# A change to a kernel

A Trainium2 kernel in raw Bass. Each change is traced through the code before it is run; then its result is given, and at the end why.

## The inputs

From the reference program:

~~~python
D_MODEL = 1024
BATCH = 1
SEQ = 512
DEPTH = 1
CHUNK = 64
HEAD_DIM = 64
D_A = 384
HEADS_A = D_A // HEAD_DIM
D_B = 256
HEADS_B = D_B // HEAD_DIM
D_C = 384
HEADS_C = D_C // HEAD_DIM
D_MIX = D_A + D_B + D_C
IN_COLS = 2 * D_A + 3 * D_B + 2 * D_C
CONV_A_WIDTH = 31
CONV_B_WIDTH = 3
SG_BLOCK = 128
PEER_HEADS = 8
D_KEY = 256
N_KEYS = 128
N_EXPERTS = N_KEYS * N_KEYS
TOPK = 16
PEER_BLOCK = 128
PLE_DIM = 256
EPS = 1e-6
D_MIX_2 = D_MODEL
SB_HEADS = 8
SB_HEAD_DIM = 64
SB_WIDTH = SB_HEADS * SB_HEAD_DIM
POOL_WINDOWS = (2, 4, 8, 16)
POOL_GROUPS = len(POOL_WINDOWS)
POOL_WIDTH = D_MIX_2 - SB_WIDTH
POOL_GROUP_DIM = POOL_WIDTH // POOL_GROUPS
IN_PROJ_COLS = 3 * SB_WIDTH + POOL_WIDTH
Q_BLOCK = 128
N_MEM = 256
MEM_HEADS = 4
MEM_HEAD_DIM = D_MODEL // MEM_HEADS
N_EXPERTS_2 = 32
TOP_K = 4
D_FF = D_MODEL
SWIGLU_LIMIT = 7.0
SWIGLU_ALPHA = 1.702
MOE_BLOCK = 128
RMS_EPS = 1e-5
_drawn_inputs = setup_inputs
def setup_inputs(seed=0):
    out = dict(first_inputs(seed))
    for name, value in second_inputs(seed + 1).items():
        if name != "x":
            out[name + "_2"] = value
    return out
def setup_inputs(seed=0):
    import zlib
    import numpy as np
    out = dict(_drawn_inputs(seed))
    spreads = {}
    factors = {'ln_c_b': 2.682,
     'g_mem_q_2': 2.695,
     'b_expert_in_2': 8.0,
     'b_expert_out_2': 8.0,
     'ln_a_b': 2.706,
     'g_ple': 2.695,
     'g_ffn': 3.083}
    for name, (base, spread) in spreads.items():
        noise = np.random.default_rng([zlib.crc32(name.encode()), seed]).standard_normal(out[name].shape)
        drawn = base * np.exp(spread * noise) if base else spread * noise
        out[name] = jnp.asarray(drawn.astype(out[name].dtype))
    for name, factor in factors.items():
        out[name] = (out[name] * factor).astype(out[name].dtype)
    return out
~~~

## The kernel

This version passes the check below. Parts that the changes do not touch are left out, as marked.

~~~python
from contextlib import ExitStack
from itertools import chain
import numpy as np
import concourse.bass as bass
from concourse import mybir
ALU = mybir.AluOpType
ACT = mybir.ActivationFunctionType
F32 = mybir.dt.float32
BF16 = mybir.dt.bfloat16
F16 = mybir.dt.float16
I32 = mybir.dt.int32
U32 = mybir.dt.uint32
AX = mybir.AxisListType.X
P = 128
S = 512
D = 1024
NT = S // P
KD = D // P
NC = 512
D_A, D_B, D_C = 384, 256, 384
TA, TB, TC = D_A // P, D_B // P, D_C // P
# ... lines 22 to 25 left out
PH = 8
NK = 128
TOPK = 16
# ... lines 29 to 40 left out
CHUNK = 4096
# ... lines 42 to 97 left out
def build(nc, t, out):
    ctx = ExitStack()
    with ctx:
        def sb(name, shape, dt=F32):
            return ctx.enter_context(nc.sbuf_tensor(name, shape, dt))
        def sem(name):
            return ctx.enter_context(nc.semaphore(name))
        arena = sb("arena", [P, 9 * CHUNK])
        wring = [arena[:, i * CHUNK:(i + 1) * CHUNK] for i in range(4)]
        tok = arena[:, 4 * CHUNK:5 * CHUNK].rearrange("p (t d) -> p t d", t=NT)
# ... lines 108 to 115 left out
        bank = ctx.enter_context(nc.psum_tensor("banks", [P, 8, NC], F32))
        def const(name, lo=0, hi=None):
            o, w = _C[name]
            return cst[:, o + lo:o + (w if hi is None else hi)]
        def param(name, lo=0, hi=None):
# ... lines 121 to 123 left out
        xn_dram = nc.dram_tensor("ffn_rows", (S, D), F32).ap()
        moe_dram = nc.dram_tensor("moe_rows", (S, D), F32).ap()
        y_dram = nc.dram_tensor("expert_rows", (OVER_AT + NBO * 64, D), F32).ap()
# ... lines 127 to 137 left out
        def steps(eng, labels):
            s = Steps(at[eng], labels)
            at[eng] = s.end()
            return s
        def cols(w, lo, n=NC, k=KD):
# ... lines 143 to 149 left out
        nth = [place[0:i + 1].count(place[i]) for i in range(len(chunks))]
# ... lines 151 to 158 left out
        def over(x, n, p=P):
            return x.rearrange("p (g o) -> p g o", o=1).to_broadcast([p, x.shape[1], n])
# ... lines 161 to 214 left out
        def region(lo, n):
            return X[:, lo:lo + n]
# ... lines 217 to 236 left out
        VAL, GATE, BG, CG, XB, U = 0, TA, 2 * TA, 2 * TA + TB, 2 * TA + 2 * TB, 2 * TA + 3 * TB
# ... lines 238 to 325 left out
        rows = region(0, NT * D).rearrange("p (t d) -> p t d", t=NT)
# ... lines 327 to 453 left out
        def mixer_tensor(eng):
# ... lines 455 to 468 left out
            def mix(i):
                for tt in range(NT):
                    for half in range(2):
                        hd = 2 * i + half
# ... lines 473 to 492 left out
            for c in range(TA):
                nc.tensor.matmul(bank[:, 4 + c, 0:S - P], const("bones"), zT[:, GATE + c, OTHERS], start=True, stop=True).then_inc(pe_done, 1)
        def mixer_gpsimd(eng):
# ... lines 496 to 504 left out
            dst = [zT[:, CG:CG + TB, :], zT[:, XB:XB + TB, :], yb_t]
            for k in range(WB):
                for c in range(TB):
                    w = param("conv_b_w", c * WB + k, c * WB + k + 1)
                    eng.tensor_scalar(dst[k][:, c, :], yb_in[:, c, k:k + S], w, None, ALU.mult).then_inc(pool_done, 1)
            for k in range(1, WB):
                for c in range(TB):
# ... lines 512 to 514 left out
                    eng.tensor_tensor(dst[0][:, c, :], dst[0][:, c, :], dst[k][:, c, :], ALU.add).then_inc(pool_done, 1)
            for c in range(TB):
                eng.wait_ge(pool_done, mixer_po["s", WB - 1, c])
                eng.tensor_tensor(mixT[:, TA + c, :], dst[0][:, c, :], zT[:, BG + c, :], ALU.mult).then_inc(pool_done, 1)
# ... lines 519 to 524 stand in the diff
        Q_PAIRS = [(1, 0, 1), (3, 1, 1), (5, 2, 1), (7, 3, 1), (9, 4, 1), (11, 5, 1), (13, 8, 0), (14, 9, 0), (15, 6, 1), (17, 7, 1),
                   (19, 10, 0), (20, 11, 0), (21, 8, 1), (23, 9, 1), (25, 12, 0), (26, 13, 0), (27, 10, 1), (29, 14, 0), (30, 15, 0),
# ... lines 527 to 529 left out
        def ends_block(c):
            return max(i for i, (g, _, _) in enumerate(STEPS_Q) if g // 4 == c) + 1
# ... lines 532 to 537 left out
        ki = region(o + 32, 2 * TOPK).bitcast(U32).rearrange("p (two k) -> p two k", two=2)
        kf = region(o + 64, 2 * TOPK).rearrange("p (two k) -> p two k", two=2)
        cv = region(o + 96, TOPK)
        ci = region(o + 112, TOPK).bitcast(U32)
        cq = region(o + 128, 2 * TOPK).bitcast(U32)
        cf = region(o + 160, 2 * TOPK)
# ... lines 544 to 551 stand in the diff
        iota16 = const("iota", 0, TOPK).rearrange("p (o i) -> p o i", o=1).to_broadcast([P, 2 * TOPK, TOPK])
# ... lines 553 to 566 stand in the diff
                return nc.vector.max(v[:, 0:8], src)
            if i == 1:
                return nc.vector.max_index(ix[:, 0:8], v[:, 0:8], src)
            if i == 2:
                return nc.vector.match_replace(src, v[:, 0:8], src, LOWEST)
            if i == 3:
# ... lines 573 to 584 stand in the diff
        at["top"] = 0
        TOP = {}
# ... lines 587 to 599 stand in the diff
        def steps_by(n):
# ... lines 601 to 614 stand in the diff
        gelu_done = sem("gelu_done")
        acts_done = sem("acts_done")
        diag_done = sem("diag_done")
        row_added = sem("row_added")
        h_added = sem("h_added")
# ... lines 620 to 633 left out
        sum_bank = [0, 2, 0, 0]
# ... lines 635 to 637 left out
        for i, (pair, _, rest) in enumerate(Q_PAIRS):
# ... lines 639 to 659 left out
        def split_biases(eng):
# ... lines 661 to 667 left out
            eng.wait_ge(pool_done, po["mid"])
            eng.tensor_tensor(B, B, bh, ALU.subtract).then_inc(pool_done, 1)
# ... lines 670 to 685 stand in the diff
        W = 2 * P
        MU = KD * W
        TILES = [(0, 1), (2,), (3,)]
        PASSES = len(TILES)
# ... lines 690 to 711 left out
        for j, unit in enumerate(unit_order):
# ... lines 713 to 727 left out
        WS = [len(x) * P for x in TILES]
# ... lines 729 to 747 left out
        WIDTH = [[W, P], [P, P, P], [P, P, P, P]]
# ... lines 749 to 895 left out
        mid_pe, mid_act, mid_dve, mid_pool = sem("mid_pe"), sem("mid_act"), sem("mid_dve"), sem("mid_pool")
# ... lines 897 to 940 left out
        class Aside:
            def __init__(self, work):
                self.work = work
                self.due = next(work, None)
            def upto(self, pair):
                while self.due is not None and self.due <= pair:
                    self.due = next(self.work, None)
            def rest(self):
                while self.due is not None:
                    self.due = next(self.work, None)
# ... lines 951 to 957 left out
        def due_of(name, s):
            return T[late_pass(s) if name in ("o2", "n3", "mq", "ma") else s].get(name, 256)
        def unit_due(name, s, u, j=1):
# ... lines 961 to 967 stand in the diff
        pT_in = sem("pT_in")
        wpool_in = sem("wpool_in")
        moe_rows_out = sem("moe_rows_out")
        searched = {}
# ... lines 972 to 977 stand in the diff
            return [x[:, i, :] for i in tiles_of(s)]
        def mid_square(eng, name, s, src, junk, ready, eps_col):
            c, n = norm_col(name, s), len(TILES[s])
            yield due_of(name, s)
            for i in range(n):
                for w in ready[i]:
                    eng.wait_ge(*w)
                nc.scalar.activation(junk[i], src[i], ACT.Square, accum_out=stat[:, c + i:c + i + 1])\
                  .then_inc(mid_act, did("act", (name + "q", s, i)))
            eng.wait_ge(*when("act", (name + "q", s, n - 1)))
            nc.scalar.activation(stat[:, c + n:c + 2 * n], stat[:, c:c + n], ACT.Sqrt, scale=1.0 / D, bias=const("eps", eps_col, eps_col + 1))\
              .then_inc(mid_act, did("act", (name + "d", s)))
# ... lines 990 to 1027 left out
        def product(eng, name, s, u, src, by_token, ready):
            use, unit = (name, s, u), (name, late_pass(s) if name in ("o2", "mq", "mo") else s, u)
            b = None
            width = W if by_token else WS[s]
            for j in range(len(TILES[s]) if by_token else 2):
                if j == 0 or len(TILES[s]) > 1:
                    yield unit_due(name, s, u, j)
                if j == 0:
                    for w in ready:
                        eng.wait_ge(*w)
                    eng.wait_ge(unit_in[unit_at[unit][0]], unit_at[unit][1])
                    b = begin(eng, use)
                w = unit_view(unit)
                for k in range(KD):
                    dst = bank[:, b, j * width:(j + 1) * width]
# ... lines 1043 to 1054 left out
        def mid_sp(sp):
# ... lines 1056 to 1059 left out
            def token_side(s):
                lo = TILES[s][0] * P
                sp.dma_start(pT[s], t["p_T"].rearrange("(k p) s -> p k s", p=P)[:, :, lo:lo + WS[s]]).then_inc(pT_in, 16)
            def store_rows(s):
                for i, tt in enumerate(TILES[s]):
                    sp.wait_ge(*when("dve", ("n4s", s, i)))
                    sp.dma_start(moe_dram[tt * P:(tt + 1) * P, :], rows2[s][:, i, :]).then_inc(moe_rows_out, 16)
            gains(t["g_final"].rearrange("(o d) -> o d", o=1))
# ... lines 1068 to 1073 stand in the diff
                    sp.wait_ge(*when("pe", read_last(unit_before[unit])))
                else:
                    sp.wait_ge(row_added, NT * GK)
                    sp.wait_ge(dot_done, NT * GK)
# ... lines 1078 to 1088 stand in the diff
                if unit == ("pg", s, 1) and s:
                    sp.wait_ge(*when("pe", ("pool", s - 1, 3)))
                    token_side(s)
                if unit == ("in2", LAST, 7):
# ... lines 1093 to 1117 left out
        def mid_gpsimd(eng, s):
# ... lines 1119 to 1122 left out
            if s == 0:
                eng.wait_ge(top, all_searched)
# ... lines 1125 to 1131 left out
            for g, win in enumerate(WINS):
                src = uT[s][:, g, :]
                step_ = 1
                for i in range(g + 1):
                    steps_ += 1
                    yield due + steps_ // 2
                    dst = pl[s][i % 2]
                    lo = 2 * step_ - 1
# ... lines 1140 to 1143 left out
                    src = dst
# ... lines 1145 to 1147 left out
                dst = pooled[s][:, g, :]
# ... lines 1149 to 1168 left out
        def kv_act(eng):
            junk = region(8192, 2 * D)
            yield from mid_square(eng, "nm", 0, mem_row, [of_k(junk[:, i * D:(i + 1) * D], 4) for i in range(2)],
                                  [[(mem_in, 16 * TM), (s_done, N_Q)], []], 1)
            for u in range(8):
                yield unit_due("kv", 0, u) + 1
                eng.wait_ge(*when("pe", ("kv", 0, u)))
                dst = kmT[:, 2 * u:2 * u + 2, :] if u < 4 else vm[:, :, (u - 4) * W:(u - 3) * W]
# ... lines 1177 to 1187 left out
        def early_pe(eng, s):
# ... lines 1189 to 1215 left out
            def sums_of(g):
# ... lines 1217 to 1219 left out
                for at_ in range(2):
                    for i in range(n):
                        for j in range(i, n):
                            dst = bank_part(s, b, at_, i)[:, WIDTH[s][i] - WIDTH[s][j]:]
# ... lines 1224 to 1226 left out
            def result_of(g):
# ... lines 1228 to 1230 left out
                for i in range(n):
                    for at_, hd in enumerate((2 * g, 2 * g + 1)):
                        r = hd % 2 * HD
                        lo = WS[s] - WIDTH[s][i]
# ... lines 1235 to 1284 left out
            for ks in (range(4, KD), range(4)):
# ... lines 1286 to 1288 left out
                for u in range(4):
                    unit = ("o2", s, u)
# ... lines 1291 to 1298 left out
        def scores_pe(eng, s):
            for j in range(2 * len(TILES[s])):
# ... lines 1301 to 1305 left out
                for e in range(2):
                    hd = 2 * hh + e
# ... lines 1308 to 1311 left out
        def turned_prob_pe(eng, s):
            for hd in range(MH):
# ... lines 1314 to 1317 left out
                for mt in range(TM):
                    for i in tiles_of(s):
                        lo = mt * WS[s] + i * P
# ... lines 1321 to 1362 left out
                yield from product(eng, "mo", s, u, xT_[s], True, ready)
            yield from mid_turn(eng, "n4", s, row_part(rows2[s]))
# ... lines 1365 to 1371 stand in the diff
                    eng.wait_ge(dot_done, 2 * GK)
                eng.wait_ge(*when("pe", ("pg", s, u)))
                nc.scalar.activation(gates2[s][:, :, u * W:(u + 1) * W], by_rows(("pg", s, u)), ACT.Tanh, scale=0.5)\
                  .then_inc(mid_act, did("act", ("pg", s, u)))
            yield from mid_square(eng, "f", s, hs, junk, [[when("dve", ("ha", s, i))] for i in tiles_of(s)], 0)
            yield from mid_square(eng, "n2", s, hs, junk, [[when("dve", ("fs", s, i))] for i in tiles_of(s)], 1)
            for u in range(8):
                yield unit_due("in2", s, u) + 1
                if u == 0 and s == 0:
                    eng.wait_ge(top, searched[2])
# ... lines 1382 to 1385 left out
                dst = (q2[s][:, 2 * u:2 * u + 2, :] if u < 2 else Ks[s][:, 2 * u - 4:2 * u - 2, :] if u < 4
# ... lines 1387 to 1389 left out
            def softplus(g):
# ... lines 1391 to 1398 left out
                nc.scalar.activation(x, x, ACT.Ln, bias=const("ones", 0, 1)).then_inc(mid_act, did("act", ("ln", s, g)))
# ... lines 1400 to 1458 left out
        def copies_act(eng, kind, s):
            for k in (1, 3):
                yield due_of("ma", s) + (5 if kind == "pt" else 7) + k // 2
                eng.wait_ge(*when("pe", (kind, s, k)))
                dst = (nT if kind == "pt" else xT_)[s][:, 2 * k:2 * k + 2, :]
# ... lines 1464 to 1487 left out
        def add_unit(eng, s, use):
            eng.wait_ge(*when("pe", use))
            hv = h[:, TILES[s][0]:TILES[s][-1] + 1, use[2] * W:(use[2] + 1) * W]
            nc.vector.tensor_tensor(hv, hv, by_rows(use), ALU.add).then_inc(mid_dve, did("dve", use))
        def early_dve(eng, s):
            hs, rows_ = rows_of_h(s), each_row(rows1[s], s)
            yield from mid_scale(eng, "n1", s, hs, rows_, False)
            yield from mid_turned(eng, "n1", s, param("g_ple"), nT[s])
            for i in tiles_of(s):
                yield due_of("e", s) + 1
                for n in range(2):
                    eng.wait_ge(*when("pe", ("e", s, i, n)))
                    if i == 0 and n == 0:
                        eng.wait_ge(*when("act", ("pg", s, 3)))
# ... lines 1502 to 1526 left out
                nc.vector.tensor_tensor(diagonals(s, x), diagonals(s, x), below(s), ALU.mult).then_inc(mid_dve, did("dve", ("mk", s, g)))
            def exponents(g):
                x, z, a = wt[s][g % len(wt[s])], zs[s][g % len(zs[s])], sp_[s][g % len(sp_[s])]
                eng.wait_ge(*when("dve", ("mk", s, g)))
                if g >= len(wt[s]):
                    eng.wait_ge(*when("pe", ("o", s, g - len(wt[s]))))
                nc.vector.tensor_tensor(x, z, a, ALU.subtract).then_inc(mid_dve, did("dve", ("t1", s, g)))
                eng.wait_ge(*when("dve", ("t1", s, g)))
# ... lines 1535 to 1555 left out
            if s == 0:
                eng.wait_ge(top, all_searched)
# ... lines 1558 to 1605 left out
        def copies_dve(eng, kind, s):
            for k in (0, 2):
                yield due_of("ma", s) + (5 if kind == "pt" else 7) + k // 2
                eng.wait_ge(*when("pe", (kind, s, k)))
                dst = (nT if kind == "pt" else xT_)[s][:, 2 * k:2 * k + 2, :]
# ... lines 1611 to 1650 left out
        with nc.Block() as block:
            @block.sync
            def _(sp):
                mixer_sync(sp)
                sp.wait_ge(dve_done, projection.dv["scale", NT - 1])
                sp.dma_start(xn_dram[P:S, :].rearrange("(t p) d -> p t d", p=P), rows[:, 1:NT, :]).then_inc(rows_out, 16)
                for c in range(2):
# ... lines 1658 to 1665 stand in the diff
                mixer_gpsimd(eng)
                between = Aside(chain(mid_gpsimd(eng, 0), mid_gpsimd(eng, 1)))
# ... lines 1668 to 1675 stand in the diff
                            eng.wait_ge(pe_done, projection.pe["p", 3, 0])
                        elif place_of[n] in (2, 3, 5):
                            eng.wait_ge(pe_done, projection.pe["p", 3, 1])
                        elif place_of[n] in (6, 7):
                            eng.wait_ge(q_done, ends_block(2))
                        elif place_of[n] == 8:
                            eng.wait_ge(top, searched[0])
# ... lines 1683 to 1691 left out
            def _(eng):
                def find(tt, hd):
                    at_ = TOP["head", tt, hd]
                    for j in range(NBEST):
                        for i in range(2):
                            g = 2 * hd + i
                            src = scores[:, row_of(tt), g, :]
                            if j:
                                eng.wait_ge(top, at_["half", i, j - 1])
                            else:
                                eng.wait_ge(s_copied, scored_by(tt, g))
                            best_step(j, src, kv[:, i, :], ki[:, i, :]).then_inc(top, 1)
                            yield
                    eng.wait_ge(top, at_["half", 1, NBEST - 1])
                    nc.vector.tensor_copy(kf, ki).then_inc(top, 1)
                    yield
                    nc.vector.tensor_tensor(c2, kv[:, 0, :].rearrange("p (i o) -> p i o", o=1).to_broadcast([P, TOPK, TOPK]),
                                            kv[:, 1, :].rearrange("p (o j) -> p o j", o=1).to_broadcast([P, TOPK, TOPK]), ALU.add)\
                      .then_inc(top, 1)
                    yield
                    for j in range(NBEST):
                        eng.wait_ge(top, at_["best", j - 1] if j else at_["cand"])
# ... lines 1714 to 1721 stand in the diff
                    yield
                    nc.vector.tensor_scalar(cq[:, TOPK:2 * TOPK], ci, 15, None, ALU.bitwise_and).then_inc(top, 1)
                    yield
                    eng.wait_ge(top, at_["and"])
                    nc.vector.tensor_copy(cf, cq).then_inc(top, 1)
                    yield
                    eng.wait_ge(top, at_["cf"])
                    nc.vector.tensor_tensor(hot3, over(cf, TOPK), iota16, ALU.is_equal).then_inc(top, 1)
                    yield
                    eng.wait_ge(top, at_["hot"])
                    nc.vector.tensor_tensor(hot4, hot4, kf.rearrange("p two (o i) -> p two o i", o=1)
                                            .to_broadcast([P, 2, TOPK, TOPK]), ALU.mult).then_inc(top, 1)
                    yield
                    eng.wait_ge(top, at_["pick"])
# ... lines 1736 to 1741 stand in the diff
                        g, lo = q // 2, q % 2
                        src = slice(g * HALF, (g + 1) * HALF)
                        nc.vector.scalar_tensor_tensor(out=spread[lo * HALF:(lo + 1) * HALF, :, g], in0=ef[src, lo * 8:lo * 8 + 8],
                                                       scalar=float(NK), in1=ef[src, TOPK + lo * 8:TOPK + lo * 8 + 8],
                                                       op0=ALU.mult, op1=ALU.add).then_inc(top, 1)
                        yield
                def weigh(tt, h0, h1):
                    at_ = TOP["gates", tt, h0, h1]
                    eng.wait_ge(exps, batches.index(("gates", tt, h0, h1)) + 1)
                    nc.vector.tensor_reduce(sm[:, h0:h1], ce[:, h0:h1, :], AX, ALU.add).then_inc(top, 1)
                    yield
                    eng.wait_ge(top, at_["sum"])
# ... lines 1754 to 1759 stand in the diff
                        src = slice(g * HALF, (g + 1) * HALF)
                        nc.vector.tensor_tensor(spread[lo * HALF:(lo + 1) * HALF, :, :, g], ce[src, h0:h1, lo * 8:lo * 8 + 8],
                                                over(sm[src, PH + h0:PH + h1], 8, HALF), ALU.mult).then_inc(top, 1)
                        yield
                def search(items):
                    for item in items:
                        if item[0] == "head":
                            yield from find(item[1], item[2])
                        else:
                            yield from weigh(item[1], item[2], item[3])
# ... lines 1770 to 1779 stand in the diff
                projection.add(eng, 0, 1)
                projection.scale(eng, 0)
# ... lines 1782 to 1796 left out
                    pass
                projection.out(eng, 3)
# ... lines 1799 to 1810 stand in the diff
                        if tt and k == (2 if sum_bank[tt] == sum_bank[tt - 1] else 6):
                            add_tile(tt - 1)
                        if n % PAIR:
                            between.upto(n // PAIR)
# ... lines 1815 to 1818 left out
            def _(eng):
                def exponentials(item):
                    _, tt, h0, h1 = item
                    eng.wait_ge(top, TOP["head", tt, h1 - 1]["sub"])
                    part = ce[:, h0:h1, :].rearrange("p h k -> p (h k)")
                    nc.scalar.activation(part, part, ACT.Exp).then_inc(exps, 1)
                def copy_q(i):
                    g, t0, t1 = STEPS_Q[i]
                    eng.wait_ge(q_done, i + 1)
                    nc.scalar.activation(qT[i % 2][:, t0 * P:t1 * P], bank[:, 4 + i % 2, t0 * P:t1 * P], ACT.Copy).then_inc(q_copied, 1)
                def copy_s(i):
# ... lines 1830 to 1834 left out
                    nc.scalar.activation(scores[:, rows_, g, :], bank[:, 6 + i % 2, :].rearrange("p (t k) -> p t k", t=NT)[:, rows_, :],
                                         ACT.Copy).then_inc(s_copied, 1)
# ... lines 1837 to 1855 left out
                def aside(pair):
                    for what, i in q_pairs.get(pair, []):
# ... lines 1858 to 1860 left out
                            copy_s(i)
                exp_at = {}
# ... lines 1863 to 1881 stand in the diff
                                             scale=gates[:, n + i:n + i + 1]).then_inc(acts_done, 1)
                    for i in range(PAIR):
# ... lines 1884 to 1894 stand in the diff
                between.rest()
                Aside(last_act(eng)).rest()
            @block.tensor
            def _(eng):
# ... lines 1899 to 1960 left out
                between = Aside(chain(kv_pe(eng), early_pe(eng, 0), early_pe(eng, 1), together_pe(eng)))
                for pair in range(NT * GK // PAIR):
# ... lines 1963 to 1975 stand in the diff
                    between.upto(pair)
                between.rest()
                Aside(last_pe(eng)).rest()
# ... lines 1979 to 2018 left out
        def small(lo, n, dt=F32, rows_=P):
# ... lines 2020 to 2028 left out
        hot = sb("hot", [3 * NE, NE], BF16)
# ... lines 2030 to 2040 left out
        GB, UB, YB, HB, XB = (0, 2), (1, 3), (4, 3), (5, 0), 6
# ... lines 2042 to 2103 left out
        with nc.Block() as block:
            @block.sync
            def _(sp):
                for s, p in enumerate(ORDER):
# ... lines 2108 to 2113 left out
                    for c in range(6):
# ... lines 2115 to 2126 left out
                        src = ew[c, :, :] if s == 0 else ew[bass.ds(e6 + c, 1), :, :].rearrange("o p n -> p (o n)")
# ... lines 2128 to 2160 left out
            def _(eng):
# ... lines 2162 to 2182 left out
                def tiles(nrows):
                    width = D * nrows // P
# ... lines 2185 to 2191 left out
                def transpose_act(i, q):
                    for j in range(2):
                        lo = (2 * q + j) * P
                        mm = nc.tensor.transpose(bank[:, HB[q], lo:lo + P], act_[i][:, lo:lo + P], ident)
                    mm.then_inc(h_t[i], 1)
                def into(b_, r0, nrows, c, w):
                    for k in range(4):
                        for tile, lo, width in tiles(nrows):
                            mm = nc.tensor.matmul(bank[tile, b_, 0:width], xT[:, c % 2 * 4 + k, r0:r0 + nrows],
                                                  w[:, k * D + lo:k * D + lo + width], start=c % 2 == 0 and k == 0, stop=False,
                                                  skip_group_check=True)
                    return mm
                def out_of(i, nrows, c, w, ks=range(4)):
                    nj = 8 * nrows // P
                    hv = hT[i].rearrange("p (j m) -> p j m", j=4)
# ... lines 2207 to 2220 left out
                for s, p in enumerate(ORDER):
                    w = [slot(placed(s, c)) for c in range(6)]
                    one_hot = hot[:, p:p + 1].to_broadcast([3 * NE, 64])
                    nth = [s + 1, seconds[s] + 1]
# ... lines 2225 to 2382 left out
                    V(nc.vector.tensor_tensor(oh[:, i, :, :], over(tf[:, i, 0:EK], NE), over_t(const("iota", 0, NE)), ALU.is_equal))
# ... lines 2384 to 2421 left out
                V(nc.vector.tensor_tensor(rowhot, line(const("iota"), NPAIR, P), over(rowa, P), ALU.is_equal))
                V(nc.vector.tensor_tensor(poshot, line(const("iota", 0, NE), NPAIR, NE), over(psel, NE), ALU.is_equal))
                eng.wait_ge(dve_done, dv["poseq"])
                ph4 = poshot.rearrange("p (t k) b -> p t (k b)", t=NT)
                V(nc.vector.tensor_tensor(ph4, ph4, over(const("tok"), EK * NE), ALU.mult))
                V(nc.vector.tensor_tensor(grid, line(pos, NE, NE), over(const("iota", 0, NE), NE), ALU.is_equal))
# ... lines 2428 to 2430 left out
                V(nc.vector.tensor_tensor(grid, grid, line(const("iota", 0, NE), NE, NE), ALU.mult))
# ... lines 2432 to 2435 left out
                V(nc.vector.tensor_scalar(hot[:, :], posf[0:3 * NE, :], cst[0:3 * NE, _C["emod"][0]:_C["emod"][0] + 1], None,
                                          ALU.is_equal))
# ... lines 2438 to 2442 left out
                V(nc.vector.tensor_tensor(oge, over(spare, MAXO), line(const("iota", 0, MAXO), NE, MAXO), ALU.is_gt))
# ... lines 2444 to 2459 left out
                V(nc.vector.tensor_tensor(qge, over(r64, MAXO - 1), line(const("iota", 1, MAXO), NPAIR, MAXO - 1), ALU.is_ge))
# ... lines 2461 to 2466 left out
                V(nc.vector.tensor_tensor(rowhot2, line(const("iota", 0, 64), NPAIR, 64), over(r2, 64), ALU.is_equal))
                eng.wait_ge(dve_done, dv["blk2s"])
                V(nc.vector.tensor_tensor(blkhot2, line(const("iota", 0, NBO), NPAIR, NBO), over(b2sel, NBO), ALU.is_equal))
                eng.wait_ge(dve_done, dv["blkeq"])
                bh4 = blkhot2.rearrange("p (t k) b -> p t (k b)", t=NT)
                V(nc.vector.tensor_tensor(bh4, bh4, over(const("tok"), EK * NBO), ALU.mult))
# ... lines 2473 to 2482 left out
                V(nc.vector.tensor_tensor(grid, line(bend2, NBO, NE), over(const("iota", 0, NBO), NE), ALU.is_le))
# ... lines 2484 to 2531 left out
                    nc.vector.tensor_scalar(hot2[:, :], cst[0:3 * NE, _C["emod"][0]:_C["emod"][0] + 64],
                                            blk2f[0:3 * NE, bass.ds(b, 1)], None, ALU.is_equal).then_inc(hot2_ready, 1)
# ... lines 2534 to 2639 left out
~~~

## The check

Each version is built for the chip and then run in the instruction-level simulator with its race detector on. The run must end, and the outputs must be finite and agree with the reference within bounds. A version can fail by a data race, a semaphore race, a deadlock, NaN or inf, wrong values, a read of memory that it has not written, or a refusal by the build. The simulator fills memory that was never written with NaN and refuses most reads of bytes that still belong to an earlier tile.

## Change 1, to the kernel above

~~~diff
--- before.py
+++ after.py
@@ -519,6 +519,8 @@
         GK = PH * TOPK
         PAIR = 2
         HALF = P // 2
+        BLOCK = P // 4
+        HT = GK // 2
         scores = region(0, NT * HH * NK).rearrange("p (t g k) -> p t g k", t=NT, g=HH)
         qT = [region(10240 + i * S, S) for i in range(2)]
         AHEAD = HH // 2
@@ -544,8 +546,10 @@
         ef = region(o + 192, 2 * TOPK)
         sm = region(o + 224, 2 * PH)
         ce = region(o + 256, PH * TOPK).rearrange("p (h k) -> p h k", h=PH)
-        cand = region(o + 512, TOPK * TOPK)
-        hot = region(o + 768, 2 * TOPK * TOPK)
+        hot = region(o + 512, 2 * TOPK * TOPK)
+        spare3 = sb("spare3", [P, 3 * D // 2])
+        cand = spare3[:, 992:992 + TOPK * TOPK]
+        which = spare3[:, 1248:1248 + TOPK]
         c2 = cand.rearrange("p (i j) -> p i j", i=TOPK)
         hot3 = hot.rearrange("p (c i) -> p c i", i=TOPK)
         hot4 = hot.rearrange("p (two c i) -> p two c i", two=2, i=TOPK)
@@ -553,14 +557,16 @@
         picked = sb("picked", [P, 2 * NT * GK])
         gates = picked[:, 0:NT * GK]
         eidx = picked[:, NT * GK:2 * NT * GK].bitcast(I32)
-        spare3 = sb("spare3", [P, 3 * D // 2])
         ident2 = spare3[:, 0:HALF]
+        ident4 = spare3[:, 960:960 + BLOCK]
         dots = spare3[:, 64:64 + GK]
         gelus = spare3[:, 192:192 + GK]
         acts = spare3[:, 320:320 + GK]
         NDIAG = 8
         diag = spare3[:, 448:448 + NDIAG * HALF].rearrange("p (b m) -> p b m", b=NDIAG)
-        twice = [tok.rearrange("p t d -> p (t d)")[:, i * 2 * D:(i + 1) * 2 * D].rearrange("p (g d) -> p g d", g=2) for i in range(2)]
+        tok_rows = tok.rearrange("p t d -> p (t d)")
+        repeated = [x.rearrange("p (g d) -> p g d", g=2) for x in (tok_rows[:, 0:2 * D], tok_rows[:, 2 * D:4 * D], region(12288, 2 * D))]
+        rows_at = [0, 0, 1, 2, 0, 1, 1, 1]
         NBEST = 5
         def best_step(i, src, v, ix):
             if i == 0:
@@ -573,12 +579,13 @@
                 return nc.vector.max(v[:, 8:16], src)
             return nc.vector.max_index(ix[:, 8:16], v[:, 8:16], src)
         HEAD = [("half", i, j) for j in range(NBEST) for i in range(2)] + ["kf", "cand"] + [("best", j) for j in range(NBEST)]
-        HEAD += ["sub", "shr", "and", "cf", "hot", "pick", "ef"] + [("idx", q) for q in range(4)]
-        GATES = ["sum", "rec"] + [("gate", q) for q in range(4)]
+        HEAD += ["sub", "shr", "and", "cf", "hot", "pick", "ef"]
+        HEAD = [HEAD + [("idx", q) for q in range(4)]] + [HEAD + [("idx", 3)]] * (NT - 1)
+        GATES = [["sum", "rec"] + [("gate", q) for q in range(4)]] + [["sum", "rec", ("gate", 3)]] * (NT - 1)
         START = [("head", 0, 0), ("gates", 0, 0, 1)]
         REST = []
         for tt in range(NT):
-            batches_of = [((0, 1), (1, 2), (2, 3), (3, 4), (4, 5), (5, 6), (6, 8)), ((0, 2), (2, 4), (4, 8)), ((0, 4), (4, 8)), ((0, 4), (4, 8))][tt]
+            batches_of = [((0, 1), (1, 2), (2, 3), (3, 4), (4, 5), (5, 6), (6, 8)), ((0, 2), (2, 4), (4, 6), (6, 8)), ((0, 4), (4, 8)), ((0, 4), (4, 8))][tt]
             for h0, h1 in batches_of[1 if tt == 0 else 0:]:
                 REST += [("head", tt, hd) for hd in range(h0, h1)] + [("gates", tt, h0, h1)]
         FIRST_EVERY, HEAD_EVERY = 12, 10
@@ -587,13 +594,13 @@
         gate_step = {}
         batches = []
         for item in START + REST:
-            TOP[item] = steps("top", HEAD if item[0] == "head" else GATES)
+            TOP[item] = steps("top", (HEAD if item[0] == "head" else GATES)[item[1]])
             if item[0] == "gates":
                 batches.append(item)
                 for hd in range(item[2], item[3]):
                     gate_step[item[1], hd] = TOP[item]["gate", 3]
         def length(item):
-            return len(HEAD if item[0] == "head" else GATES)
+            return len((HEAD if item[0] == "head" else GATES)[item[1]])
         ALL_STEPS = sum(length(item) for item in REST)
         FIRST_STEPS = sum(length(item) for item in REST if item[1] == 0)
         FIRST_DOTS, OTHER_DOTS = FIRST_EVERY * (PH - 1), HEAD_EVERY * (NT - 1) * PH
@@ -601,14 +608,22 @@
             if n < FIRST_DOTS:
                 return -(-FIRST_STEPS * n // FIRST_DOTS)
             return min(ALL_STEPS, FIRST_STEPS - (FIRST_STEPS - ALL_STEPS) * (n - FIRST_DOTS) // OTHER_DOTS)
+        last_of, seen = {}, 0
+        for item in REST:
+            seen += length(item)
+            last_of[item] = next(n for n in range(NT * GK) if steps_by(n + 1) >= seen) // PAIR
+        weighed = [item for item in batches if item[1]]
+        gates_by = {(item[1], hd): 16 * (i + 1) for i, item in enumerate(weighed) for hd in range(item[2], item[3])}
         top = sem("top_steps")
+        index_spread = sem("index_spread")
+        gates_spread = sem("gates_spread")
         exps = sem("top_exp")
         q_done = sem("q_done")
         q_copied = sem("q_copied")
         s_done = sem("s_done")
         s_copied = sem("s_copied")
         rows_out = sem("peer_rows_out")
-        rows_once = [sem(f"rows_once{i}") for i in range(2)]
+        rows_once = [sem(f"rows_once{i}") for i in range(3)]
         rows_twice = sem("rows_twice")
         ident2_ok = sem("ident2_ok")
         dot_done = sem("dot_done")
@@ -670,16 +685,24 @@
             eng.wait_ge(pool_done, po["r2"])
             eng.tensor_copy(b3[2 * NE:3 * NE, :], B[2 * NE:3 * NE, :]).then_inc(pool_done, 1)
             eng.tensor_copy(b3[NE:2 * NE, :], bh[NE:2 * NE, :]).then_inc(pool_done, 1)
-        def load_once(sp, tt):
-            for g in range(2):
-                sp.dma_start(twice[tt % 2][0:HALF, g, :], xn_dram[tt * P + g * HALF:tt * P + (g + 1) * HALF, :])\
-                  .then_inc(rows_once[tt % 2], 16)
+        COPIED = (2, 3, 4, 5)
+        COPY_AT = {56: 2, 60: 3, 120: 4, 154: 5}
+        loaded_by = {ht: 16 * sum(1 if x in COPIED else 4 for x in range(2, ht + 1) if rows_at[x] == rows_at[ht]) for ht in range(2, 2 * NT)}
+        def load_rows(sp, ht):
+            src = xn_dram[ht * HALF:(ht + 1) * HALF, :].rearrange("(g p) d -> p g d", g=2)
+            for j in range(1 if ht in COPIED else 4):
+                sp.dma_start(repeated[rows_at[ht]][j * BLOCK:(j + 1) * BLOCK, :, :], src).then_inc(rows_once[rows_at[ht]], 16)
         def copy_first_rows(g, lo):
-            nc.scalar.activation(twice[0][lo * HALF:(lo + 1) * HALF, g, :], rows[g * HALF:(g + 1) * HALF, 0, :], ACT.Copy)\
+            nc.scalar.activation(repeated[0][lo * HALF:(lo + 1) * HALF, g, :], rows[g * HALF:(g + 1) * HALF, 0, :], ACT.Copy)\
               .then_inc(rows_twice, 1)
-        def copy_twice(eng, tt):
-            eng.wait_ge(rows_once[tt % 2], 32 * ((tt + 1) // 2))
-            nc.scalar.activation(twice[tt % 2][HALF:P, :, :], twice[tt % 2][0:HALF, :, :], ACT.Copy).then_inc(rows_twice, 1)
+        def copy_rows_on(eng, ht, part):
+            x = repeated[rows_at[ht]]
+            n = (1 + part) * BLOCK
+            if part == 0:
+                eng.wait_ge(rows_once[rows_at[ht]], loaded_by[ht])
+            else:
+                eng.wait_ge(rows_twice, 4 + 2 * COPIED.index(ht) + 1)
+            nc.scalar.activation(x[n:2 * n, :, :], x[0:n, :, :], ACT.Copy).then_inc(rows_twice, 1)
         row_at = at["row"]
         at["row"] += 32
         SCALE = (D // MH) ** -0.5
@@ -961,7 +984,7 @@
             if name == "kv":
                 return T_KV + (5 * u + 3 * j) // 2
             if name in ("o2", "mq"):
-                return due_of(name, s) + 2 * u + (s if s else j // 2)
+                return due_of(name, s) + (15 * u + 5 * (2 if s else j)) // 6
             return due_of(name, s) + int(PACE[s] * (u + j / 2))
         unit_rows = t["mid_w"]
         mem_in = sem("mem_in")
@@ -972,6 +995,8 @@
         for tt in range(NT):
             searched[tt] = TOP["head", tt, PH - 1]["half", 1, NBEST - 1]
         all_searched = at["top"]
+        def added_by(tt):
+            return 1 + 3 * tt
         def rows_of_h(s):
             return [h[:, tt, :] for tt in TILES[s]]
         def each_row(x, s):
@@ -1068,6 +1093,10 @@
             token_side(0)
             for j, unit in enumerate(unit_order):
                 name, s, u = unit
+                if unit in (("pg", 1, 2), ("o2", 1, 2)):
+                    ht = 6 if name == "pg" else 7
+                    sp.wait_ge(dot_done, ht * HT)
+                    load_rows(sp, ht)
                 if j < 2:
                     sp.wait_ge(q_done, N_Q)
                 elif unit_before[unit] is not None:
@@ -1078,11 +1107,11 @@
                 sp.dma_start(unit_words(unit), unit_rows[unit_row[name, u], :, :]).then_inc(unit_in[unit_at[unit][0]], 16)
                 if unit == ("kv", 0, 3):
                     sp.wait_ge(dot_done, GK)
-                    load_once(sp, 2)
+                    load_rows(sp, 4)
                 if unit == ("in2", 0, 1):
                     sp.wait_ge(*when("dve", ("ha", 0, 1)))
-                    sp.wait_ge(dot_done, 2 * GK)
-                    load_once(sp, 3)
+                    sp.wait_ge(dot_done, 3 * HT)
+                    load_rows(sp, 5)
                 if unit == ("in2", s, 3):
                     sp.wait_ge(*when("pe", ("e", s, len(TILES[s]) - 1, 1)))
                     sp.dma_start(wpool, t["w_pool_2"][0].rearrange("g c e -> c g e")).then_inc(wpool_in, 16)
@@ -1365,7 +1394,7 @@
         def early_act(eng, s):
             hs, junk = rows_of_h(s), each_row(rows1[s], s)
             free_rows = [(top, searched[1])] if s == 0 else []
-            yield from mid_square(eng, "n1", s, hs, junk, [[(h_added, TILES[s][-1] + 1)] + free_rows] + [[]], 0)
+            yield from mid_square(eng, "n1", s, hs, junk, [[(h_added, added_by(TILES[s][-1]))] + free_rows] + [[]], 0)
             for u in range(4):
                 yield unit_due("pg", s, u) + 1
                 if u == 0 and s == 0:
@@ -1658,8 +1687,9 @@
                     sp.wait_ge(q_done, ends_block(c))
                     load_chunk(sp, C_Q + 2 + c)
                 sp.wait_ge(rows_out, 16)
+                load_rows(sp, 3)
                 sp.wait_ge(row_added, second_use + 1)
-                load_once(sp, 1)
+                load_rows(sp, 2)
                 mid_sp(sp)
             @block.gpsimd
             def _(eng):
@@ -1668,8 +1698,10 @@
                 for tt in range(NT):
                     for k in range(GK):
                         n = tt * GK + k
-                        if k % TOPK == 0:
+                        if tt == 0 and k % TOPK == 0:
                             eng.wait_ge(top, TOP["head", tt, k // TOPK]["idx", 3])
+                        if tt and k < HT and k % 8 == 0:
+                            eng.wait_ge(index_spread, 16 * ((tt - 1) * PH + k // 8 + 1))
                         if freed_by[n] is not None:
                             eng.wait_ge(row_added, freed_by[n] + 1)
                         elif place_of[n] in (0, 1):
@@ -1714,8 +1746,10 @@
                         best_step(j, cand, cv, ci).then_inc(top, 1)
                         yield
                     eng.wait_ge(top, at_["best", NBEST - 1])
-                    if tt and hd == 0:
-                        eng.wait_ge(top, gate_step[tt - 1, PH - 1])
+                    if tt == 1 and hd == 0:
+                        eng.wait_ge(top, gate_step[0, PH - 1])
+                    if tt > 1 and hd == 0:
+                        eng.wait_ge(gates_spread, 16 * sum(item[1] < tt for item in weighed))
                     nc.vector.tensor_tensor(ce[:, hd, :], cv, cv[:, 0:1].to_broadcast([P, TOPK]), ALU.subtract).then_inc(top, 1)
                     yield
                     nc.vector.tensor_scalar(cq[:, 0:TOPK], ci, 4, None, ALU.logical_shift_right).then_inc(top, 1)
@@ -1736,6 +1770,14 @@
                     nc.vector.tensor_reduce(ef, hot3, AX, ALU.add).then_inc(top, 1)
                     yield
                     eng.wait_ge(top, at_["ef"])
+                    if tt:
+                        nth = (tt - 1) * PH + hd
+                        if nth:
+                            eng.wait_ge(index_spread, 16 * nth)
+                        nc.vector.scalar_tensor_tensor(out=which, in0=ef[:, 0:TOPK], scalar=float(NK), in1=ef[:, TOPK:2 * TOPK],
+                                                       op0=ALU.mult, op1=ALU.add).then_inc(top, 1)
+                        yield
+                        return
                     base = tt * GK + hd * TOPK
                     spread = eidx[:, base:base + TOPK].rearrange("p (i g) -> p i g", g=2)
                     for q in range(4):
@@ -1754,6 +1796,11 @@
                     nc.vector.reciprocal(sm[:, PH + h0:PH + h1], sm[:, h0:h1]).then_inc(top, 1)
                     yield
                     eng.wait_ge(top, at_["rec"])
+                    if tt:
+                        part = ce[:, h0:h1, :]
+                        nc.vector.tensor_tensor(part, part, over(sm[:, PH + h0:PH + h1], TOPK), ALU.mult).then_inc(top, 1)
+                        yield
+                        return
                     spread = gates[:, tt * GK + h0 * TOPK:tt * GK + h1 * TOPK].rearrange("p (h i g) -> p h i g", i=8, g=2)
                     for q in range(4):
                         g, lo = q // 2, q % 2
@@ -1770,10 +1817,17 @@
                 def add_tile(tt):
                     eng.wait_ge(row_added, (tt + 1) * GK)
                     b = sum_bank[tt]
-                    nc.vector.tensor_tensor(h[:, tt, :], h[:, tt, :], bank[:, b:b + 2, :].rearrange("p b n -> p (b n)"),
-                                            ALU.add).then_inc(h_added, 1)
+                    if tt == 0:
+                        nc.vector.tensor_tensor(h[:, tt, :], h[:, tt, :], bank[:, b:b + 2, :].rearrange("p b n -> p (b n)"),
+                                                ALU.add).then_inc(h_added, 1)
+                    else:
+                        nc.vector.tensor_tensor(h[:, tt, 0:NC], h[:, tt, 0:NC], bank[:, b, :], ALU.add).then_inc(h_added, 1)
+                        for lo in (0, HALF):
+                            hv = h[lo:lo + HALF, tt, NC:D]
+                            nc.vector.tensor_tensor(hv, hv, bank[HALF - lo:P - lo, b + 1, :], ALU.add).then_inc(h_added, 1)
                 mixer_vector(eng)
                 nc.vector.tensor_tensor(ident2, ident[:, 0:HALF], ident[:, HALF:P], ALU.add).then_inc(ident2_ok, 1)
+                nc.vector.tensor_tensor(ident4, const("iota", 0, BLOCK), const("emod", 0, BLOCK), ALU.is_equal).then_inc(ident2_ok, 1)
                 opening = search(START)
                 eng.wait_ge(row_in, projection.row_at)
                 projection.add(eng, 0, 0)
@@ -1799,12 +1853,19 @@
                 ahead = search(REST)
                 between = Aside(chain(kv_dve(eng), early_dve(eng, 0), early_dve(eng, 1), together_dve(eng)))
                 for tt in range(NT):
-                    eng.wait_ge(rows_twice, tt + 4)
                     for k in range(GK):
                         n = tt * GK + k
+                        ht = n // HT
+                        if n % HT == 0:
+                            if ht == 0:
+                                eng.wait_ge(rows_twice, 4)
+                            elif ht in COPIED:
+                                eng.wait_ge(rows_twice, 4 + 2 * (COPIED.index(ht) + 1))
+                            elif ht > 1:
+                                eng.wait_ge(rows_once[rows_at[ht]], loaded_by[ht])
                         eng.wait_ge(row_in_slot[place_of[n]], landing[n])
                         u = places[place_of[n]][:, 0:D]
-                        nc.vector.scalar_tensor_tensor(out=u, in0=u, scalar=1.0, in1=twice[tt % 2][:, n % 2, :], op0=ALU.mult,
+                        nc.vector.scalar_tensor_tensor(out=u, in0=u, scalar=1.0, in1=repeated[rows_at[ht]][:, n % 2, :], op0=ALU.mult,
                                                        op1=ALU.mult, accum_out=dots[:, k:k + 1]).then_inc(dot_done, 1)
                         for _ in range(steps_by(n + 1) - steps_by(n)):
                             next(ahead, None)
@@ -1863,19 +1924,45 @@
                 seen = 0
                 for item in REST:
                     if item[0] == "gates":
-                        last_sub = seen - len(HEAD) + HEAD.index("sub")
+                        last_sub = seen - len(HEAD[item[1]]) + HEAD[item[1]].index("sub")
                         n = next(n for n in range(NT * GK) if steps_by(n + 1) > last_sub)
                         exp_at[n // PAIR] = item
                     seen += length(item)
-                eng.wait_ge(ident2_ok, 1)
+                def spread_out():
+                    heads, nth = 0, 0
+                    for item in REST:
+                        kind, tt, h0 = item[0:3]
+                        if tt == 0:
+                            continue
+                        for two in range(2):
+                            yield last_of[item] + two
+                            if two == 0:
+                                eng.wait_ge(top, TOP[item]["idx" if kind == "head" else "gate", 3])
+                            for block in (2 * two, 2 * two + 1):
+                                src = slice(block * BLOCK, (block + 1) * BLOCK)
+                                at_ = tt * GK + two * HT + 8 * h0
+                                for j in range(4):
+                                    dst = slice(j * BLOCK, (j + 1) * BLOCK)
+                                    if kind == "head":
+                                        nc.scalar.activation(eidx[dst, at_:at_ + 8].rearrange("p (i g) -> p i g", g=2)[:, :, block % 2],
+                                                             which[src, 4 * j:4 * j + 4], ACT.Copy).then_inc(index_spread, 1)
+                                    else:
+                                        h1 = item[3]
+                                        nc.scalar.activation(gates[dst, at_:at_ + 8 * (h1 - h0)]
+                                                             .rearrange("p (h i g) -> p h i g", i=4, g=2)[:, :, :, block % 2],
+                                                             ce[src, h0:h1, 4 * j:4 * j + 4], ACT.Copy).then_inc(gates_spread, 1)
+                eng.wait_ge(ident2_ok, 2)
+                spreading = Aside(spread_out())
                 between = Aside(chain(kv_act(eng), early_act(eng, 0), early_act(eng, 1), together_act(eng)))
                 for pair in range(NT * GK // PAIR):
                     n = PAIR * pair
                     tt, k = n // GK, n % GK
                     eng.wait_ge(dot_done, n + PAIR)
                     nc.scalar.activation(gelus[:, k:k + PAIR], dots[:, k:k + PAIR], ACT.Gelu_apprx_tanh).then_inc(gelu_done, 1)
-                    if k % TOPK == 0:
+                    if tt == 0 and k % TOPK == 0:
                         eng.wait_ge(top, gate_step[tt, k // TOPK])
+                    if tt and k % HT % 8 == 0:
+                        eng.wait_ge(gates_spread, gates_by[tt, k % HT // 8])
                     eng.wait_ge(gelu_done, pair + 1)
                     for i in range(PAIR):
                         nc.scalar.activation(acts[:, k + i:k + i + 1], gelus[:, k + i:k + i + 1], ACT.Copy,
@@ -1884,11 +1971,14 @@
                         eng.wait_ge(acts_done, n + i + 1)
                         if n + i >= NDIAG:
                             eng.wait_ge(row_added, n + i - NDIAG + 1)
-                        nc.scalar.activation(diag[:, (n + i) % NDIAG, :], ident2, ACT.Copy,
+                        width = BLOCK if tt else HALF
+                        nc.scalar.activation(diag[:, (n + i) % NDIAG, 0:width], ident4 if tt else ident2, ACT.Copy,
                                              scale=acts[:, k + i:k + i + 1]).then_inc(diag_done, 1)
                     aside(pair)
-                    if pair % (GK // PAIR) == GK // PAIR - 8 and tt + 1 < NT:
-                        copy_twice(eng, tt + 1)
+                    for part in range(2):
+                        if pair - part in COPY_AT:
+                            copy_rows_on(eng, COPY_AT[pair - part], part)
+                    spreading.upto(pair)
                     if pair in exp_at:
                         exponentials(exp_at[pair])
                     between.upto(pair)
@@ -1963,13 +2053,19 @@
                     n = PAIR * pair
                     tt, k = n // GK, n % GK
                     if k == 0 and sum_bank[tt] in sum_bank[0:tt]:
-                        eng.wait_ge(h_added, 1 + max(x for x in range(tt) if sum_bank[x] == sum_bank[tt]))
+                        eng.wait_ge(h_added, added_by(max(x for x in range(tt) if sum_bank[x] == sum_bank[tt])))
                     eng.wait_ge(diag_done, n + PAIR)
                     for half in range(2):
                         for g in range(PAIR):
-                            mm = nc.tensor.matmul(bank[g * HALF:(g + 1) * HALF, sum_bank[tt] + half, :], diag[:, (n + g) % NDIAG, :],
+                            if tt:
+                                lo, width = (2 * (k // HT) + g + 2 * half) % 4 * BLOCK, BLOCK
+                                first, last = k % HT == 0, k % HT == HT - PAIR
+                            else:
+                                lo, width = g * HALF, HALF
+                                first, last = k == 0, k == GK - PAIR
+                            mm = nc.tensor.matmul(bank[lo:lo + width, sum_bank[tt] + half, :], diag[:, (n + g) % NDIAG, 0:width],
                                                   places[place_of[n + g]][:, D + half * NC:D + (half + 1) * NC],
-                                                  start=k == 0, stop=k == GK - PAIR, skip_group_check=True)
+                                                  start=first, stop=last, skip_group_check=True)
                             if half:
                                 mm.then_inc(row_added, 1)
                     aside(pair)
~~~

### Trace

1. Hunks in order.
 - Constants BLOCK=32 and HT=64 are added.
 - `hot` moves to o+512. `cand` and a new `which` move into `spare3` (992:1248, 1248:1264). `ident4` takes 960:992.
 - `twice` becomes `repeated` with three buffers: tok first half, tok second half, and region(12288, 2048). `rows_at` is [0,0,1,2,0,1,1,1].
 - HEAD and GATES become per-tile lists. Tile 1 has batches (0,2),(2,4),(4,6),(6,8).
 - `last_of`, `gates_by`, `index_spread`, `gates_spread` and a third `rows_once` are new.
 - `load_rows`, `copy_rows_on` and COPY_AT replace `load_once` and `copy_twice`.
 - The due times of o2/mq change. `added_by(tt)=1+3*tt` replaces the old `h_added` counts.
 - The sync queue places loads 2..7. GpSimd waits on `index_spread`.
 - DVE writes `which` or normalises `ce` in place, and ACT spreads both.
 - Matmuls become 32 columns wide for tt>0, with `add_tile` split into three adds.

2. `spare3` columns: ident2 0:64, dots 64:192, gelus 192:320, acts 320:448, diag 448:960, ident4 960:992, cand 992:1248, which 1248:1264, inside 1536. No printed name overlaps. `hot` is now o+512..o+1024. The value of o is in left-out lines; qT ends at 11264, and an o of 11264 would end `hot` exactly at 12288, but that is not printed.

3. Step lists. The right-hand side uses the old HEAD twice, so tile 0 gets 24+4=28 labels and the others 24+1=25. GATES are 6 and 3. In `find`, tt>0 makes one increment after "ef" (`which`) and returns. `weigh` makes sum, rec and one multiply. The counts match the labels.

4. Schedule. Tile 0 in REST: 7·28+6·6=232 steps over 84 dots. The rest: 212+206+206=624 over 240 dots, 2.6 per dot. Tile 1 is complete at 444 steps, n=165, pair 82, with its second half spread at pair 83. Tile 3 finishes near n=323, so the spreading generator is exhausted inside the loop.

5. Can the `which` handshake lock? DVE waits `index_spread` ≥ 16*nth before rewriting `which`, about 9.6 dots after the previous head's last step. ACT spreads the second half at pair last_of+1, which needs at most 4 dots beyond the start of pair last_of. Each head gives 2·2·4=16 increments, so ACT is there first. The reading side waits on TOP[item]["idx",3]. That closes both RAW and WAR.

6. Exponentials run after `spreading.upto(pair)`. Could ACT wait for a gate step that needs an exponential later in the same pair? "sub" is label index 17 of 25 and the last label is 24, so 7 steps, or at least 2 dots, separate them. The exponential is therefore at an earlier pair than the head's spread, or at the latest one whose head spread needs only "idx", which needs no exponential. The gates item's own spread comes after the head's second half at last_of+1, so the exponential has been issued.

7. GpSimd, tt=1: k=0 needs 16 and k=56 needs 128. Head 7 is found by about n=164 and spread by pair 83, while the dot using it is n=184. k≥64 needs all eight heads, already waited for at k=56. ACT's self-wait `gates_by`: head 6 of tile 1 is batch 4, value 64, needed at n=176 (pair 88), produced at pair 83. Tile 2's first "sub" waits for 64 as well, about 7 dots after the batch ends; that is reached.

8. Layout. `eidx[32j+m, tt*128+64*two+8*hd+2*i+g]` takes expert 4j+i of token 32*(2*two+g)+m. `repeated[..][32j+m, g]` holds xn row ht*64+32g+m. Dot n uses g=n%2. `gates` has the same order. Values agree. ACT Copy of fp32 ids below 16384 into an int32 view is exact.

9. Is `ident4` four stacked identities? It compares iota 0..31 with emod. The printed uses of emod (a one-hot of width 64 over 3*NE partitions) fit p mod 32. Partitions 96..127 are not shown.

10. Matmul: lo=((2*(k//64)+g+2*half)%4)*32. At k=0: quadrants 0,1 in the first bank, 2,3 in the second. At k=64: swapped. Each bank × quadrant gets its own `start` at k%64=0. The Trainium skill's PSUM page makes the zero region bank × written quadrants, so the other groups keep their bits. `add_tile` adds the first bank straight and the second crossed: h[0:64] with bank[64:128], h[64:128] with bank[0:64]. This inverts the swap. There is one SBUF and one PSUM input, so the two-SBUF-input quadrant rule does not apply.

11. `h_added`: tile 0 gives 1, tile 1 reaches 4, tile 2 reaches 7. PE for tt=2 waits 1 and for tt=3 waits 7. add_tile(2) runs at k=2 of tile 3 and needs only row_added 384, so no cycle forms.

12. Row loads. loaded_by: ht2 16, ht3 16, ht4 16, ht5 32, ht6 96, ht7 160. Slot 1 WAR: ht5 waits ("ha",0,1) and dot_done 192, ht6 384, ht7 448, each count the end of the preceding dots on that slot. Slot 0: ht4 waits dot_done 128. The increments of two `load_rows` calls on one slot never overlap, since each load is consumed first. `rows_twice`: 4, then 6,8,10,12, with part 1 waiting 5,7,9,11. This is consistent with DVE's waits.

13. Buffer 2, region(12288..14336), is written after `rows_out` 16. Who used those columns before, and whether kv buffers lie there while n<256, is in left-out lines. No printed view conflicts: kv junk is 8192..10240.

14. Queue position. ht5 is copied at pair 154, and its load waits ("ha",0,1). Tile 1's sum is added at n=262 (pair 131), leaving 23 pairs. ht6 is issued before the wait of ("pg",1,2), which keeps it clear of tile 2's own sum at n=386. ht7 waits its turn before ("o2",1,2), and DVE stops at n=448 until it arrives. If earlier units are read only at due times past pair 223, this locks. The T table is left out; the changed o2 dues and COPY_AT do not show such a value.

15. Weighing. The printed handshakes, counts, layout and PSUM groups all close. The riskiest new access is the single-buffered slot 1: its data safety closes with `sp.wait_ge(dot_done, ht * HT)`, and its liveness depends on the unprinted schedule. A deadlock at ht5 or ht7 is the leading failure, then a race on region 12288. The forecast is a pass.

Verdict before the run: it passes the check (chance of passing: 68 in 100).

### Result

The version failed with a data race.

~~~text
RaceCondition: Single-core race (core 0)
WRITE(arena) without proper synchronization with prior op READ(arena) which is Activation instruction #1487, but this WRITE is only synchronized with Activation instructions through #1473.
Prior Instruction I-8914 : ACT Activation wait:S[top_steps]>=890 out=[dt.float32@picked_set+416:[[1024, 32], [2, 16]]] in=[dt.float32@arena_set+32064:[[36864, 32], [16, 4], [1, 4]], 0, 1, 0] func=ActivationFunctionType.Copy  update:S[gates_spread]++1
Current Instruction I-5377 : DVE TensorTensor wait:S[mid_dve]>=33 out=[dt.float32@arena_set+31744:[[36864, 128], [1, 768]]] in=[dt.float32@arena_set+20480:[[36864, 128], [1, 768]], dt.float32@arena_set+21248:[[36864, 128], [1, 768]]] op=AluOpType.subtract  update:S[mid_dve]++1
~~~

## Trying a fix

The prior read is an ACT copy of `ce[0:32, 4:8, 0:4]` to `gates` column 416 = 3*128+32: tile 3's last gates item, waiting `top` 890. The current write is DVE's `x, z, a` subtract in `exponents`, 768 wide, over those `ce` columns. `all_searched` = 890 counts the search steps only; before the change DVE read `ce` itself, now `spread_out` reads it later. DVE needs all 8 weighed items: `gates_spread` 128; GpSimd, whose printed `all_searched` wait counts the same steps, may need them too. That last copy sits at pair 162, because head 7's second half is due at 161+1 and holds it back. A DVE wait due at 161 would lock, so both halves must run at `last_of`; exponentials come at least one pair earlier.

~~~diff
--- before.py
+++ after.py
@@ -1159,4 +1159,6 @@
             eng.wait_ge(*when("act", ("in2", s, 7)))
             prev = ("pad", s)
+            if s == 0:
+                eng.wait_ge(gates_spread, 16 * len(weighed))
             for g, win in enumerate(WINS):
                 src = uT[s][:, g, :]
@@ -1560,4 +1562,6 @@
                 if g >= len(wt[s]):
                     eng.wait_ge(*when("pe", ("o", s, g - len(wt[s]))))
+                if s == 0:
+                    eng.wait_ge(gates_spread, 16 * len(weighed))
                 nc.vector.tensor_tensor(x, z, a, ALU.subtract).then_inc(mid_dve, did("dve", ("t1", s, g)))
                 eng.wait_ge(*when("dve", ("t1", s, g)))
@@ -1936,5 +1940,5 @@
                             continue
                         for two in range(2):
-                            yield last_of[item] + two
+                            yield last_of[item]
                             if two == 0:
                                 eng.wait_ge(top, TOP[item]["idx" if kind == "head" else "gate", 3])
~~~

Count 128 is the last `gates_spread` increment, so the subtract follows every read of `ce`. ACT reaches it in pair 161, which needs only dots through 323 and the steps already issued with them, before ACT's own `between.upto`, so no lock should form. The remaining risk is an unprinted DVE, GpSimd or DMA write over `ce` ahead of the new waits, or another fault in region 12288 or the row loads that this race hid. Chance of passing: 66 in 100.

The patched version passed the check.

The pass bears out the race; the patched version was not run on a chip. By the code, the DVE wait orders the reported write after the reported read. The try lays the last copy's pair 162 to head 7's second half alone; that holds back the gates item's first half, and the item's own second half is itself due at 161 + 1. The try also says "both halves must run at `last_of`", but the due pair of `exponents` is left out, so that hunk guards against a guessed lock and gives up the one-pair stagger. Where `mid_gpsimd` writes is unprinted too, so its wait may be more order than needed.

## Why change 1 failed

The deciding rule is in the Trainium skill's overview: engines run in parallel, ordered only by semaphores, and unsynchronised access to the same memory is a real hazard.

In the kernel before the change the last read of `ce` was DVE's own, in `weigh`, whose ("gate", 3) increment `all_searched` covers. After the change ACT reads `ce` once that count is reached, and nothing made DVE's subtract over the same columns wait for those reads. A chip could therefore get wrong gate weights; not run.

The trace in hindsight. No step asked who overwrites `ce` after the last of its new reads, those of tile 3. Step 5 followed the reuse of `which` only. Step 7 checked `gates_spread` for the next tile's "sub", and not for what follows tile 3, where no next tile exists. Step 2 looked at where `cand`, `which` and `hot` moved, but `ce` stayed in place while its last reader changed engine.

The printed code gave the hint: DVE and GpSimd wait `top, all_searched` when s == 0, which suggests that search scratch is reused afterwards. `TOP[item]["gate", 3]` of the last item is exactly that count, and ACT waits for it before it reads.

Step 15's "The printed handshakes, counts, layout and PSUM groups all close" was therefore false. It also named slot 1 as the riskiest new access. Its two named worries, a deadlock at ht5 or ht7 and a race on region 12288, are not what failed; the patched version keeps the row loads and that region unchanged and passed. The step counts of 232, 624 and n near 323 recount correctly.

To carry over. When a change moves the last read of a scratch buffer to another engine, find every later write over that buffer and check that it is ordered after the new reader's completion, directly or through other waits, the last iteration included.
